# Scan phase on the vector engine: operand preparation for the next group split in two and moved into the last two levels of the current group

A Trainium2 kernel in raw Bass, reviewed for correctness before it was run.

## The reference

~~~python
import jax
import jax.numpy as jnp
from jax import lax
import numpy as np
D_MODEL = 1024
BATCH = 1
SEQ = 1024
DEPTH = 2
GRID_W = 64
CTX_LEN = 256
N_MIXERS = 2
N_ATTN_LAYERS = (DEPTH + N_MIXERS - 1) // N_MIXERS
N_RWKV_LAYERS = DEPTH // N_MIXERS
N_MOD = 6
NORM_EPS = 1e-6
N_HEADS = 16
N_KV_HEADS = 4
HEAD_DIM = D_MODEL // N_HEADS
Q_DIM = N_HEADS * HEAD_DIM
KV_DIM = N_KV_HEADS * HEAD_DIM
ROPE_THETA = 10000.0
Q_BLOCK = 128
RWKV_HEAD = 64
RWKV_HEADS = D_MODEL // RWKV_HEAD
DECAY_LORA = 64
AAA_LORA = 64
GATE_LORA = 160
GN_EPS = 64e-5
N_DIRS = 2
D_FF = 2816
CONV_W = 3
kernel_name = 'hybrid_attn_rwkv7_convffn_dit'
def rms_norm(x):
    xf = x.astype(jnp.float32)
    return (xf * lax.rsqrt(jnp.mean(xf * xf, axis=-1, keepdims=True) + NORM_EPS)).astype(x.dtype)
def modulate(x, shift, scale):
    return rms_norm(x) * (1.0 + scale) + shift
def centred_shift(x):
    xp = jnp.pad(x, ((0, 0), (1, 1), (0, 0)))
    return 0.5 * (xp[:, :-2] + xp[:, 2:])
def centred_dwconv(x, w, b):
    t = x.shape[1]
    p = CONV_W // 2
    xp = jnp.pad(x, ((0, 0), (p, p), (0, 0)))
    return sum(w[j] * xp[:, j:j + t] for j in range(CONV_W)) + b
def axial_rope_tables(n_tokens):
    rows = n_tokens // GRID_W
    row = jnp.repeat(jnp.arange(rows, dtype=jnp.float32), GRID_W)
    col = jnp.tile(jnp.arange(GRID_W, dtype=jnp.float32), rows)
    n_freq = HEAD_DIM // 4
    inv_freq = ROPE_THETA ** (-jnp.arange(n_freq, dtype=jnp.float32) / n_freq)
    ang = jnp.concatenate([row[:, None] * inv_freq, col[:, None] * inv_freq], axis=-1)
    return jnp.cos(ang), jnp.sin(ang)
def apply_rope(x, cos, sin):
    xp = x.reshape(*x.shape[:-1], HEAD_DIM // 2, 2)
    x0, x1 = xp[..., 0], xp[..., 1]
    c = cos[None, :, None, :].astype(x.dtype)
    s = sin[None, :, None, :].astype(x.dtype)
    return jnp.stack([x0 * c - x1 * s, x0 * s + x1 * c], axis=-1).reshape(x.shape)
def gqa_attend(q, k, v):
    s = jnp.einsum('bqhgd,bkhd->bhgqk', q, k).astype(jnp.float32) * (HEAD_DIM ** -0.5)
    p = jax.nn.softmax(s, axis=-1).astype(v.dtype)
    return jnp.einsum('bhgqk,bkhd->bqhgd', p, v)
def attention_mixer(h_lat, h_ctx, w_qkv, q_gain, k_gain, w_o, cos, sin, need_ctx_out):
    n_group = N_HEADS // N_KV_HEADS
    def project(h):
        b, t, _ = h.shape
        q, k, v = jnp.split(h @ w_qkv, [Q_DIM, Q_DIM + KV_DIM], axis=-1)
        q = rms_norm(q.reshape(b, t, N_HEADS, HEAD_DIM)) * q_gain
        k = rms_norm(k.reshape(b, t, N_KV_HEADS, HEAD_DIM)) * k_gain
        return q, k, v.reshape(b, t, N_KV_HEADS, HEAD_DIM)
    q_l, k_l, v_l = project(h_lat)
    q_c, k_c, v_c = project(h_ctx)
    q_l = apply_rope(q_l, cos, sin)
    k_l = apply_rope(k_l, cos, sin)
    k_all = jnp.concatenate([k_c, k_l], axis=1)
    v_all = jnp.concatenate([v_c, v_l], axis=1)
    b, s, _ = h_lat.shape
    n_blk = s // Q_BLOCK
    q_blk = jnp.moveaxis(q_l.reshape(b, n_blk, Q_BLOCK, N_KV_HEADS, n_group, HEAD_DIM), 1, 0)
    o_l = lax.map(lambda qb: gqa_attend(qb, k_all, v_all), q_blk)
    o_l = jnp.moveaxis(o_l, 0, 1).reshape(b, s, Q_DIM) @ w_o
    o_c = None
    if need_ctx_out:
        c_len = h_ctx.shape[1]
        o_c = gqa_attend(q_c.reshape(b, c_len, N_KV_HEADS, n_group, HEAD_DIM), k_c, v_c)
        o_c = o_c.reshape(b, c_len, Q_DIM) @ w_o
    return o_l, o_c
def rwkv_heads(t):
    return t.reshape(t.shape[0], t.shape[1], RWKV_HEADS, RWKV_HEAD)
def l2_normalize(x):
    xf = x.astype(jnp.float32)
    return (xf / jnp.maximum(jnp.sqrt(jnp.sum(xf * xf, axis=-1, keepdims=True)), 1e-12)).astype(x.dtype)
def wkv7_scan(state0, decay, k, v, a, b, r, reverse):
    emit = r is not None
    seq = (decay, k, v, a, b) + ((r,) if emit else ())
    xs = tuple(jnp.moveaxis(t, 1, 0) for t in seq)
    def step(S, inp):
        d_t, k_t, v_t, a_t, b_t = inp[:5]
        sa = jnp.einsum('bhvk,bhk->bhv', S, a_t)
        S = S * d_t[:, :, None, :] + sa[..., None] * b_t[:, :, None, :] + v_t[..., None] * k_t[:, :, None, :]
        y = jnp.einsum('bhvk,bhk->bhv', S, inp[5]) if emit else None
        return S, y
    S, ys = lax.scan(step, state0, xs, reverse=reverse)
    return S, (jnp.moveaxis(ys, 0, 1) if emit else None)
def rwkv7_mixer(h_lat, h_ctx, mu, w_r, w_k, w_v, w_o, decay_w0, decay_w1, decay_w2,
                aaa_a0, aaa_a1, aaa_a2, gate_g1, gate_g2, k_k, k_a, r_k, gn_w, gn_b, need_ctx_out):
    def scan_inputs(h):
        xx = centred_shift(h) - h
        xw, xk, xv, xa = (h + xx * mu[i] for i in (1, 2, 3, 4))
        k = xk @ w_k
        v = rwkv_heads(xv @ w_v)
        kk = l2_normalize(rwkv_heads(k * k_k))
        dirs = []
        for d in range(N_DIRS):
            w_log = -jax.nn.softplus(-(decay_w0[d] + jnp.tanh(xw @ decay_w1[d]) @ decay_w2[d])) - 0.5
            a = jax.nn.sigmoid(aaa_a0[d] + (xa @ aaa_a1[d]) @ aaa_a2[d])
            decay = rwkv_heads(jnp.exp(-jnp.exp(w_log)))
            k_d = rwkv_heads(k * (1.0 + (a - 1.0) * k_a))
            dirs.append((decay, k_d, -kk, kk * rwkv_heads(a)))
        return xx, v, dirs
    def receptance(h, xx):
        return rwkv_heads((h + xx * mu[0]) @ w_r)
    def readout(h, xx, r, v, dirs, y):
        b, t, _ = h.shape
        mean = jnp.mean(y, axis=-1, keepdims=True)
        var = jnp.mean(jnp.square(y - mean), axis=-1, keepdims=True)
        y_n = ((y - mean) * lax.rsqrt(var + GN_EPS)).reshape(b, t, D_MODEL).astype(h.dtype) * gn_w + gn_b
        bonus = sum(jnp.sum(r * k_d * r_k, axis=-1, keepdims=True) for (_, k_d, _, _) in dirs) * v
        g = jax.nn.sigmoid((h + xx * mu[5]) @ gate_g1) @ gate_g2
        return ((y_n + bonus.reshape(b, t, D_MODEL)) * g) @ w_o
    b = h_lat.shape[0]
    xx_c, v_c, dirs_c = scan_inputs(h_ctx)
    xx_l, v_l, dirs_l = scan_inputs(h_lat)
    r_c = receptance(h_ctx, xx_c) if need_ctx_out else None
    r_l = receptance(h_lat, xx_l)
    state0 = jnp.zeros((b, RWKV_HEADS, RWKV_HEAD, RWKV_HEAD), jnp.float32)
    ys_l, ys_c = [], []
    for d in range(N_DIRS):
        reverse = d == 1
        dec_c, kd_c, a_c, b_c = dirs_c[d]
        s_ctx, y_c = wkv7_scan(state0, dec_c, kd_c, v_c, a_c, b_c, r_c, reverse)
        dec_l, kd_l, a_l, b_l = dirs_l[d]
        _, y_l = wkv7_scan(s_ctx, dec_l, kd_l, v_l, a_l, b_l, r_l, reverse)
        ys_l.append(y_l)
        ys_c.append(y_c)
    o_l = readout(h_lat, xx_l, r_l, v_l, dirs_l, sum(ys_l))
    o_c = readout(h_ctx, xx_c, r_c, v_c, dirs_c, sum(ys_c)) if need_ctx_out else None
    return o_l, o_c
def conv_ffn(h, w_up, conv_w, conv_b, w_down):
    u = centred_dwconv(h @ w_up, conv_w, conv_b)
    gate, val = jnp.split(u, 2, axis=-1)
    return (jax.nn.silu(gate) * val) @ w_down
def setup_inputs(seed: int = 0) -> dict:
    key = jax.random.key(seed)
    ks = iter(jax.random.split(key, 40))
    D = D_MODEL
    def nrm(shape, scale):
        return jax.random.normal(next(ks), shape, jnp.float32) * scale
    def gain(shape):
        return 1.0 + nrm(shape, 0.05)
    return {
        'x': nrm((BATCH, SEQ, D), 1.0),
        'c': nrm((BATCH, D), 1.0),
        'ctx': nrm((BATCH, CTX_LEN, D), 1.0),
        'c_ctx': nrm((D,), 1.0),
        'ada_w': nrm((DEPTH, D, N_MOD * D), 0.5 * D ** -0.5),
        'ada_b': nrm((DEPTH, N_MOD * D), 0.02),
        'attn_w_qkv': nrm((N_ATTN_LAYERS, D, Q_DIM + 2 * KV_DIM), D ** -0.5),
        'attn_q_gain': gain((N_ATTN_LAYERS, HEAD_DIM)),
        'attn_k_gain': gain((N_ATTN_LAYERS, HEAD_DIM)),
        'attn_w_o': nrm((N_ATTN_LAYERS, Q_DIM, D), Q_DIM ** -0.5),
        'rwkv_mu': jax.random.uniform(next(ks), (N_RWKV_LAYERS, 6, D), jnp.float32),
        'rwkv_w_r': nrm((N_RWKV_LAYERS, D, D), D ** -0.5),
        'rwkv_w_k': nrm((N_RWKV_LAYERS, D, D), D ** -0.5),
        'rwkv_w_v': nrm((N_RWKV_LAYERS, D, D), D ** -0.5),
        'rwkv_w_o': nrm((N_RWKV_LAYERS, D, D), D ** -0.5),
        'rwkv_decay_w0': jax.random.uniform(next(ks), (N_RWKV_LAYERS, N_DIRS, D), jnp.float32, minval=-7.0, maxval=-2.0),
        'rwkv_decay_w1': nrm((N_RWKV_LAYERS, N_DIRS, D, DECAY_LORA), D ** -0.5),
        'rwkv_decay_w2': nrm((N_RWKV_LAYERS, N_DIRS, DECAY_LORA, D), 0.1 * DECAY_LORA ** -0.5),
        'rwkv_aaa_a0': nrm((N_RWKV_LAYERS, N_DIRS, D), 0.1),
        'rwkv_aaa_a1': nrm((N_RWKV_LAYERS, N_DIRS, D, AAA_LORA), D ** -0.5),
        'rwkv_aaa_a2': nrm((N_RWKV_LAYERS, N_DIRS, AAA_LORA, D), 0.1 * AAA_LORA ** -0.5),
        'rwkv_gate_g1': nrm((N_RWKV_LAYERS, D, GATE_LORA), D ** -0.5),
        'rwkv_gate_g2': nrm((N_RWKV_LAYERS, GATE_LORA, D), GATE_LORA ** -0.5),
        'rwkv_k_k': 0.85 + nrm((N_RWKV_LAYERS, D), 0.05),
        'rwkv_k_a': gain((N_RWKV_LAYERS, D)),
        'rwkv_r_k': nrm((N_RWKV_LAYERS, RWKV_HEADS, RWKV_HEAD), 0.1),
        'rwkv_gn_w': gain((N_RWKV_LAYERS, D)),
        'rwkv_gn_b': nrm((N_RWKV_LAYERS, D), 0.02),
        'ffn_w_up': nrm((DEPTH, D, 2 * D_FF), D ** -0.5),
        'ffn_conv_w': nrm((DEPTH, CONV_W, 2 * D_FF), CONV_W ** -0.5),
        'ffn_conv_b': nrm((DEPTH, 2 * D_FF), 0.02),
        'ffn_w_down': nrm((DEPTH, D_FF, D), D_FF ** -0.5),
        'final_gain': gain((D,)),
    }
def reference(x, c, ctx, c_ctx, ada_w, ada_b, attn_w_qkv, attn_q_gain, attn_k_gain, attn_w_o,
              rwkv_mu, rwkv_w_r, rwkv_w_k, rwkv_w_v, rwkv_w_o, rwkv_decay_w0, rwkv_decay_w1, rwkv_decay_w2,
              rwkv_aaa_a0, rwkv_aaa_a1, rwkv_aaa_a2, rwkv_gate_g1, rwkv_gate_g2, rwkv_k_k, rwkv_k_a, rwkv_r_k,
              rwkv_gn_w, rwkv_gn_b, ffn_w_up, ffn_conv_w, ffn_conv_b, ffn_w_down, final_gain):
    cos, sin = axial_rope_tables(x.shape[1])
    x_lat, x_ctx = x, ctx
    for i in range(DEPTH):
        ctx_out = i < DEPTH - 1
        j = i // N_MIXERS
        mod_l = (jax.nn.silu(c) @ ada_w[i] + ada_b[i])[:, None, :]
        mod_c = (jax.nn.silu(c_ctx) @ ada_w[i] + ada_b[i])[None, None, :]
        sh1_l, sc1_l, g1_l, sh2_l, sc2_l, g2_l = jnp.split(mod_l, N_MOD, axis=-1)
        sh1_c, sc1_c, g1_c, sh2_c, sc2_c, g2_c = jnp.split(mod_c, N_MOD, axis=-1)
        h_l = modulate(x_lat, sh1_l, sc1_l)
        h_c = modulate(x_ctx, sh1_c, sc1_c)
        if i % N_MIXERS == 0:
            y_l, y_c = attention_mixer(h_l, h_c, attn_w_qkv[j], attn_q_gain[j], attn_k_gain[j], attn_w_o[j],
                                       cos, sin, ctx_out)
        else:
            y_l, y_c = rwkv7_mixer(h_l, h_c, rwkv_mu[j], rwkv_w_r[j], rwkv_w_k[j], rwkv_w_v[j], rwkv_w_o[j],
                                   rwkv_decay_w0[j], rwkv_decay_w1[j], rwkv_decay_w2[j],
                                   rwkv_aaa_a0[j], rwkv_aaa_a1[j], rwkv_aaa_a2[j],
                                   rwkv_gate_g1[j], rwkv_gate_g2[j], rwkv_k_k[j], rwkv_k_a[j], rwkv_r_k[j],
                                   rwkv_gn_w[j], rwkv_gn_b[j], ctx_out)
        x_lat = x_lat + g1_l * y_l
        x_lat = x_lat + g2_l * conv_ffn(modulate(x_lat, sh2_l, sc2_l),
                                        ffn_w_up[i], ffn_conv_w[i], ffn_conv_b[i], ffn_w_down[i])
        if ctx_out:
            x_ctx = x_ctx + g1_c * y_c
            x_ctx = x_ctx + g2_c * conv_ffn(modulate(x_ctx, sh2_c, sc2_c),
                                            ffn_w_up[i], ffn_conv_w[i], ffn_conv_b[i], ffn_w_down[i])
    return rms_norm(x_lat) * final_gain
_drawn_inputs = setup_inputs
def setup_inputs(seed=0):
    import zlib
    import numpy as np
    out = dict(_drawn_inputs(seed))
    spreads = {}
    factors = {'attn_q_gain': 8.0,
     'attn_k_gain': 8.0,
     'rwkv_decay_w1': 8.0,
     'rwkv_decay_w2': 8.0,
     'rwkv_aaa_a0': 8.0,
     'rwkv_aaa_a1': 8.0,
     'rwkv_aaa_a2': 8.0,
     'rwkv_gn_w': 7.161,
     'rwkv_gn_b': 31.785,
     'ffn_conv_b': 6.805}
    for name, (base, spread) in spreads.items():
        noise = np.random.default_rng([zlib.crc32(name.encode()), seed]).standard_normal(out[name].shape)
        drawn = base * np.exp(spread * noise) if base else spread * noise
        out[name] = jnp.asarray(drawn.astype(out[name].dtype))
    for name, factor in factors.items():
        out[name] = (out[name] * factor).astype(out[name].dtype)
    return out
~~~

## The kernel before

This version passed the check below.

Parts that the change does not touch are left out, as marked.

~~~python
from contextlib import ExitStack
import concourse.bass as bass
from concourse import mybir
import numpy as np
F32 = mybir.dt.float32
ALU = mybir.AluOpType
ACT = mybir.ActivationFunctionType
AX_X = mybir.AxisListType.X
ds = bass.ds
P = 128
D = 1024
KD = D // P
TC, TL = 256, 1024
T = TC + TL
H, HKV, DH = 16, 4, 64
FF = 2816
FJ = FF // P
FH = FJ // 2
CH = 64
NU = 8
GT = 4 * CH
NGR = T // GT
NPAIR = H // 2
LEVELS = [2, 4, 8, 16, 32]
EPS, GN_EPS = 1e-6, 64e-5
DECAY = float(np.exp(-0.5))
NLEV = 11
SLICES = [(0, TC, 1), (TC, 512, 0), (TC + 512, 512, 0)]
LAT = SLICES[1:]
PADW = T + 4
def padded(t0):
    return t0 + 1 if t0 < TC else t0 + 2
VEC = {}
# ... lines 34 to 38 left out
NVEC = _at
CST = {"mean1024": 0, "mean64": 128, "sum64": 256, "swap": 384, "ident": 512, "masks": 640}
NCST = 640 + NLEV * 2 * CH
# ... lines 42 to 50 left out
def program(nc, stop, a_xT, a_cT, a_vec, a_cst, a_rope, a_adaw, a_wqk, a_wv, a_wo, a_wup, a_wdn,
# ... lines 52 to 78 left out
    k_dram = nc.dram_tensor("k_scratch", (KD, P, T), F32, kind="Internal").ap()
    n_dram = nc.dram_tensor("kk_scratch", (KD, P, T), F32, kind="Internal").ap()
    v_dram = nc.dram_tensor("v_scratch", (KD, P, T), F32, kind="Internal").ap()
    r_dram = nc.dram_tensor("r_scratch", (KD, P, T), F32, kind="Internal").ap()
    with ExitStack() as ctx:
        SB = ctx.enter_context(nc.sbuf_tensor("SB", [P, 52900], F32))
        PS = ctx.enter_context(nc.psum_tensor("PS", [P, 4096], F32))
# ... lines 86 to 90 left out
        def sem(name):
            return ctx.enter_context(nc.semaphore(name))
        def bank(b, n=1):
            return PS[:, b * 512:(b + n) * 512]
        XL = take(KD * TL)
        MOD = take(192)
        SCL = take(64)
        VECS = take(NVEC)
        CSTS = take(NCST)
        SILU = take(16)
        DER = take(48)
        WS = [take(FH * P) for _ in range(2)]
        KA = take(4)
        NEG = take(16)
        XC = take(KD * TC)
# ... lines 106 to 219 left out
        STAGES = ["start", "ada", "norm_a0", "qk", "heads", "attention", "wo", "norm_f0", "ffn0", "norm_a1", "shift",
# ... lines 221 to 337 left out
        AH = take(KD * T)
        QK = take(10 * T)
        VT = take(10 * HKV * DH)
        KDUP = take(HKV * T)
        ROPE = take(2 * T)
        at_tmp = top[0]
        WV = take(KD * HKV * DH)
        sq_at = top[0]
        top[0] = at_tmp
        SQQ = take(T)
        T1 = take(T)
        top[0] = base + KD * T + 10 * T + 10 * HKV * DH + HKV * T
        PB = [take(T) for _ in range(2)]
        PTB = take(T)
        QS = [[take(P) for _ in range(2)] for _ in range(2)]
        OS = [take(P) for _ in range(2)]
        MXN = take(4)
        RSUM = take(4)
        RINV = take(4)
# ... lines 357 to 361 left out
        FHB = take(KD * T)
        G = take(FH * T)
        UB = [take(PADW) for _ in range(2)]
        CB = [take(PADW) for _ in range(2)]
        SQf = [take(512) for _ in range(2)]
        RRf = take(512)
        HW = SB[:, base - KD * TC:base - KD * TC + T]
        top[0] = base
        HP = take(KD * PADW)
        XX = take(KD * PADW)
        MX1 = take(KD * PADW)
        HA = take(T)
        HG = take(2 * TL)
        STG = [take(T) for _ in range(2)]
        SQr = [STG[0][:, 0:512], STG[0][:, 512:1024]]
        RRr = STG[1][:, 0:512]
        KF = HP[:, 0:KD * T]
        NF = XX[:, 0:KD * T]
        top[0] = base
        YS = take(KD * TL)
        KIN = take(4 * 2 * GT)
        W2 = take(4 * P)
        TZ = take(2 * GT)
        TA = take(2 * GT)
        F1 = take(GT)
        IN = take(2 * GT)
        EX = take(2 * GT)
        XN = take(2 * GT)
        TK = take(2 * GT)
        TB = take(2 * GT)
        BH = take(4 * GT)
        BK = take(4 * GT)
        PCS = [take(NU) for _ in range(2)]
        AR = [take(2 * 2 * GT) for _ in range(2)]
        BT = [take(2 * 2 * GT) for _ in range(2)]
        AAK, ARB, ARK, GS = ([take(2 * GT) for _ in range(2)] for _ in range(4))
        VST = [take(4 * GT) for _ in range(2)]
        NB = take(4 * GT)
        GTS = take(2 * GT)
        ZS = take(4 * GT)
        MST = take(P)
        MP = take(P)
        MS = [take(2 * P) for _ in range(2)]
        WSB = take(2 * P)
        USB = take(2 * P)
        CM = STG[0][:, 0:GT]
        assert top[0] <= base + 3 * KD * PADW, top[0] - base - 3 * KD * PADW
        top[0] = base + KD * TL
        RIN = [take(3 * TL) for _ in range(2)]
        RW2 = [take(2 * P) for _ in range(2)]
        RG2 = [take(2 * P) for _ in range(2)]
        RSEL = take(64 + 20 * DH + T)
        SQY = [take(TL) for _ in range(2)]
        RTA = take(2 * TL)
        KRY = take(TL)
        RBY = take(TL)
        BVY = take(TL)
# ... lines 419 to 453 left out
        def att_pe(pe, a):
# ... lines 455 to 471 left out
            def unit(i, u, last):
# ... lines 473 to 475 left out
                hp, _ = att_cols(a, i, tt)
                nxt = None if last and u >= 2 else att_ahead(a, i, u, 2)
                left = list(range(len(pieces))) if nxt else []
                pe.wait_ge(s_pr, n + 3)
                for g, tiles in enumerate(groups):
# ... lines 481 to 488 left out
                    if left:
                        scores(*nxt, left.pop(0))
                    if g == 0 and u == 2:
                        turn_out(0, n + 2)
                while left:
# ... lines 494 to 519 left out
        def att_dve(dve, a):
# ... lines 521 to 525 left out
            def unit(i, u, last):
                tt, hh = u // 2, u % 2
                n = (i + a["it0"]) * 4 + u
                for g in range(1, len(groups), 2):
# ... lines 530 to 532 left out
                    dve.tensor_copy(PTB[:, groups[g][0] * P:groups[g][0] * P + w],
                                    PS[:, 6 * 512:6 * 512 + w]).then_inc(s_ptd, 1)
                if not (last and u >= 2):
                    row_max(*att_ahead(a, i, u, 2))
                dve.wait_ge(s_pr, n + 3)
# ... lines 538 to 548 left out
        def att_act(act, a):
# ... lines 550 to 560 left out
            def unit(i, u, last):
                n = (i + a["it0"]) * 4 + u
                for g in range(0, len(groups), 2):
# ... lines 564 to 568 left out
                    if g == 0:
                        if u == 2:
                            turned_out(i, 0)
                        if not (last and u == 3):
                            probs(*att_ahead(a, i, u, 1))
                if u == 3:
# ... lines 575 to 577 left out
        PIECES = [(0, 512), (512, 512), (1024, 256)]
# ... lines 579 to 609 left out
        QT = 10
# ... lines 611 to 717 left out
        KQ, KR = STG
# ... lines 719 to 750 left out
        STRICT, STRICT_T, INCL_T, EYE, FIRST_T = 6, 7, 8, 9, 10
        NL = len(LEVELS)
        NI = 2 * NGR
        HEADS = [slice(0, 64), slice(64, 128)]
# ... lines 755 to 785 left out
        def scan_pe(pe):
# ... lines 787 to 812 left out
            def chain_w(q, c, s):
                m, par = MS[s % 2], c % 2
                pe.wait_ge(s_St, state_count(q, c, s))
                apart(pe)
                for h in range(2):
                    for d in range(2):
                        u = scan_unit(d, s)
                        o = PS[HEADS[h], d * CH:(d + 1) * CH]
                        pe.matmul(o, AR[par][:, u * P:u * P + CH], two(m, h, d), start=True, stop=False)
                        mm = pe.matmul(o, AAK[par][:, u * CH:(u + 1) * CH], spread(VST[par])(h, u),
                                       start=False, stop=True)
                mm.then_inc(s_W, 1)
            def chain_u(q, c, s):
                it, par = q * NI + c, c % 2
                pe.wait_ge(s_Wc, it * 4 + s + 1)
                apart(pe)
                for h in range(2):
                    for d in range(2):
                        u = scan_unit(d, s)
                        mm = pe.matmul(PS[HEADS[h], P + d * CH:P + (d + 1) * CH], GS[par][:, u * CH:(u + 1) * CH],
                                       two(WSB, h, d), start=True, stop=True)
                mm.then_inc(s_U, 1)
            def chain_d(q, c, s):
                it, par = q * NI + c, c % 2
                m = MS[s % 2]
                pe.wait_ge(s_Uc, it * 4 + s + 1)
                apart(pe)
                for h in range(2):
                    for d in range(2):
                        u = scan_unit(d, s)
                        o = PS[HEADS[h], 2 * P + d * CH:2 * P + (d + 1) * CH]
                        pe.matmul(o, BT[par][:, u * CH:(u + 1) * CH], two(USB, h, d), start=True, stop=False)
                        mm = pe.matmul(o, BT[par][:, (NU + u) * CH:(NU + u + 1) * CH], spread(VST[par])(h, u),
                                       start=False, stop=True)
                mm.then_inc(s_D, 1)
# ... lines 848 to 852 left out
                for h in range(2):
                    for d in range(2):
                        u = scan_unit(d, s)
                        o = PS[HEADS[h], 512 + u * CH:512 + (u + 1) * CH]
                        pe.matmul(o, AR[par][:, u * P + CH:(u + 1) * P], two(m, h, d), start=True, stop=False)
                        pe.matmul(o, ARB[par][:, u * CH:(u + 1) * CH], two(USB, h, d), start=False, stop=False)
                        mm = pe.matmul(o, ARK[par][:, u * CH:(u + 1) * CH], spread(VST[par])(h, u),
                                       start=False, stop=True)
                if s == 3:
                    mm.then_inc(s_y, 1)
            def body(q, i):
                it, par = q * NI + i, i % 2
                c = i - 1
                if c >= 0:
                    pe.wait_ge(s_trc, (it - 1) * 2 + 2)
                    chain_w(q, c, 0)
                pe.wait_ge(s_hat, it + 2)
                apart(pe)
                per_head(s_s1, 6, stacked(AR[par], 0, P), spread(BH))
                if c >= 0:
                    chain_u(q, c, 0)
                n = CH if is_context(i) else P
                for x, b in ((2, BH), (4, BK)):
                    for h in range(2):
                        for u in range(NU):
                            o = x * 512 + u * P
                            mm = pe.matmul(PS[HEADS[h], o:o + n], spread(b)(h, u), AR[par][:, u * P:u * P + n],
                                           start=True, stop=True)
                    mm.then_inc(s_s1, 1)
                    if c >= 0:
                        if x == 2:
                            chain_d(q, c, 0)
                        else:
                            chain_w(q, c, 1)
                pe.wait_ge(s_vc, it + 1)
                apart(pe)
                turn(s_tr, BH)
                if c >= 0:
                    chain_u(q, c, 1)
                pe.wait_ge(s_m1, it + 1)
                for lv in range(NL):
                    pe.wait_ge(s_g, it * (NL + 1) + lv + 1)
                    apart(pe)
                    per_head(s_z, 4, spread(NB), stacked(GS[par]))
                    if c >= 0:
                        if lv == 0:
                            chain_d(q, c, 1)
                        elif lv == 1:
                            chain_u(q, c, 2)
                        elif lv == 2:
                            chain_w(q, c, 3)
                        elif lv == 3:
                            chain_d(q, c, 3)
                    if lv == 1 and i + 1 < NI:
                        lora(q, i + 1)
                    pe.wait_ge(s_tt, it * NL + lv + 1)
                    pe.wait_ge(s_zc, it * NL + lv + 1)
                    apart(pe)
                    per_head(s_gz, 5, stacked(GTS), spread(ZS))
                    if lv < NL - 1:
                        per_head(s_tz, 2, spread(ZS), stacked(GTS))
                    if c >= 0:
                        if lv == 0:
                            chain_w(q, c, 2)
                        elif lv == 1:
                            chain_d(q, c, 2)
                        elif lv == 2:
                            chain_u(q, c, 3)
                    if lv == 1:
                        pe.wait_ge(s_trc, it * 2 + 1)
                        apart(pe)
                        turn(s_tr, BK)
                    if lv == 3 and i + 1 < NI:
                        pe.wait_ge(s_trc, it * 2 + 2)
                        apart(pe)
                        turn(s_vt, KIN, 2 * 2 * GT)
            with pe.Fori(0, NPAIR // 2) as q:
                lora(q, 0)
                turn(s_vt, KIN, 2 * 2 * GT)
                for i in range(NI):
                    body(q, i)
                pe.wait_ge(s_trc, q * (2 * NI) + 2 * NI)
                pe.wait_ge(s_g, q * (NI * (NL + 1)) + NI * (NL + 1))
                for s in range(4):
                    chain_w(q, NI - 1, s)
                    chain_u(q, NI - 1, s)
                    chain_d(q, NI - 1, s)
        def scan_act(act):
            def tanhs(q, i):
                pair = q * 2 + i // NGR
                act.wait_ge(s_lz, q * NI + i + 1)
                apart(act)
                for d in range(2):
                    act.activation(TZ[:, d * GT:(d + 1) * GT], PS[:, 3 * 512 + d * GT:3 * 512 + (d + 1) * GT], ACT.Tanh,
                                   bias=DER[:, ds(pair + d * 8, 1)], scale=0.5)
                for d in range(2):
                    i_ = act.activation(TA[:, d * GT:(d + 1) * GT], PS[:, 6 * 512 + d * GT:6 * 512 + (d + 1) * GT],
                                        ACT.Tanh, bias=DER[:, ds(pair + 16 + d * 8, 1)], scale=0.5)
                i_.then_inc(s_th, 1)
            def powers(q, i):
                act.wait_ge(s_cum, q * NI + i + 1)
                act.activation(XN, IN, ACT.Exp, scale=DECAY)
                act.activation(EX, EX, ACT.Exp, scale=-DECAY)
                act.drain()
                act.activation(IN, IN, ACT.Exp, scale=-DECAY).then_inc(s_xp, 1)
            def values(q, i):
                act.wait_ge(s_vt, q * NI + i + 2)
                for h in range(2):
                    i_ = act.activation(own(VST[i % 2], h), bank(7)[HEADS[h]], ACT.Copy)
                i_.then_inc(s_vc, 1)
            def turned(q, i, x):
                act.wait_ge(s_tr, (q * NI + i) * 2 + x + 1)
                act.activation(BT[i % 2][:, x * 512:(x + 1) * 512], bank(7), ACT.Copy).then_inc(s_trc, 1)
            def copy_w(q, c, s):
                if c >= 0:
                    act.wait_ge(s_W, (q * NI + c) * 4 + s + 1)
                    for h in range(2):
                        i_ = act.activation(own(WSB, h), PS[HEADS[h], 0:P], ACT.Copy)
                    i_.then_inc(s_Wc, 1)
            def copy_u(q, c, s):
                if c >= 0:
                    act.wait_ge(s_U, (q * NI + c) * 4 + s + 1)
                    for h in range(2):
                        i_ = act.activation(own(USB, h), PS[HEADS[h], P:2 * P], ACT.Copy)
                    i_.then_inc(s_Uc, 1)
            with act.Fori(0, NPAIR // 2) as q:
                tanhs(q, 0)
                values(q, 0)
                powers(q, 0)
                for i in range(NI):
                    c = i - 1
                    copy_w(q, c, 0)
                    copy_u(q, c, 0)
                    copy_w(q, c, 1)
                    turned(q, i, 0)
                    copy_u(q, c, 1)
                    copy_w(q, c, 2)
                    copy_u(q, c, 2)
                    if i + 1 < NI:
                        tanhs(q, i + 1)
                    turned(q, i, 1)
                    copy_w(q, c, 3)
                    copy_u(q, c, 3)
                    if i + 1 < NI:
                        powers(q, i + 1)
                        values(q, i + 1)
                for s in range(4):
                    copy_w(q, NI - 1, s)
                    copy_u(q, NI - 1, s)
        def scan_pool(pool):
            with pool.Fori(0, NPAIR // 2) as q:
                for i in range(NI):
                    it = q * NI + i
                    pool.wait_ge(s_kin, it * 112 + 112)
                    pool.wait_ge(s_cum, it + 1)
                    apart(pool)
                    ka = 2 * (i // NGR)
                    pool.tensor_scalar(TK, TA, KA[:, ka:ka + 1], KA[:, ka + 1:ka + 2], ALU.mult, ALU.add)
                    pool.tensor_scalar(TB, TA, 0.5, 0.5, ALU.mult, ALU.add)
                    pool.drain()
                    pool.tensor_tensor(TK, TK, KIN[:, 0:2 * GT], ALU.mult)
                    pool.tensor_tensor(TB, TB, KIN[:, 2 * GT:4 * GT], ALU.mult).then_inc(s_kd, 1)
        def scan_dve(dve):
            def sums(q, i):
                dve.wait_ge(s_th, q * NI + i + 1)
                dve.tensor_scalar(TZ, TZ, 0.5, 0.5, ALU.mult, ALU.add)
                dve.drain()
                sg = [TZ[:, 0:GT], TZ[:, GT:2 * GT]]
                i0, i1, e0, e1 = IN[:, 0:GT], IN[:, GT:2 * GT], EX[:, 0:GT], EX[:, GT:2 * GT]
                dve.tensor_tensor_scan(i0, CM, sg[0], 0.0, ALU.mult, ALU.add)
                dve.tensor_tensor_scan(F1, CM, sg[1], 0.0, ALU.mult, ALU.add)
                dve.drain()
                dve.tensor_tensor(e0, i0, sg[0], ALU.subtract)
                dve.tensor_tensor(units(e1), units(F1)[:, :, CH - 1:CH].broadcast_to([P, 4, CH]), units(F1), ALU.subtract)
                dve.drain()
                dve.tensor_tensor(i1, e1, sg[1], ALU.add).then_inc(s_cum, 1)
            def hats(q, i):
                par = i % 2
                dve.wait_ge(s_kd, q * NI + i + 2)
                dve.wait_ge(s_xp, q * NI + i + 1)
                for h in range(2):
                    dve.tensor_tensor(own(BH, h), TB[HEADS[h]], XN[HEADS[h]], ALU.mult)
                    dve.tensor_tensor(own(BK, h), TK[HEADS[h]], XN[HEADS[h]], ALU.mult)
                ar = AR[par].rearrange("p (u x t) -> p u x t", u=NU, x=2)
                if not is_context(i):
                    dve.wait_ge(s_rin, latent_before(q, i) * 32 + 32)
                    dve.tensor_tensor(ar[:, :, 1, :], units(KIN[:, 6 * GT:8 * GT]), units(IN), ALU.mult)
                dve.tensor_copy(PCS[par][:, 0:4], units(IN)[:, 0:4, CH - 1])
                dve.tensor_copy(PCS[par][:, 4:8], units(IN)[:, 4:8, 0])
                dve.scalar_tensor_tensor(ar[:, :, 0, :], units(KIN[:, 2 * GT:4 * GT]), -1.0, units(EX), ALU.mult, ALU.mult
                                         ).then_inc(s_hat, 1)
            def zero_state(c):
                if is_context(c):
                    dve.memset(MST, 0.0)
                    dve.memset(MS[0], 0.0).then_inc(s_St, 1)
                    dve.drain()
            def chain(q, c, s):
                if c < 0:
                    return
                nxt = MS[(s + 1) % 2]
                pc = [PCS[c % 2][:, scan_unit(d, s):scan_unit(d, s) + 1] for d in range(2)]
                for d in range(2):
                    dve.tensor_scalar(MP[:, d * CH:(d + 1) * CH], MST[:, d * CH:(d + 1) * CH], pc[d], None, ALU.mult)
                dve.drain()
                dve.wait_ge(s_D, (q * NI + c) * 4 + s + 1)
                for d in range(2):
                    dve.scalar_tensor_tensor(MST[:, d * CH:(d + 1) * CH], PS[:, 2 * P + d * CH:2 * P + (d + 1) * CH],
                                             pc[d], MP[:, d * CH:(d + 1) * CH], ALU.mult, ALU.add)
                dve.drain()
                for h in range(2):
                    i_ = dve.tensor_copy(own(nxt, h), MST[HEADS[h]])
                i_.then_inc(s_St, 1)
                dve.drain()
            def add_y(q, c):
                if c < 0 or is_context(c):
                    return
                dve.wait_ge(s_y, latent_before(q, c) + 1)
                g = c % NGR
                for d, t0 in enumerate(((g - 1) * GT, (4 - g) * GT)):
                    ys = YS[:, ds((q * 2 + c // NGR) * TL + t0, GT)]
                    i_ = dve.tensor_tensor(ys, ys, PS[:, 512 + d * GT:512 + (d + 1) * GT], ALU.add)
                i_.then_inc(s_yc, 1)
                dve.drain()
            def middle(q, i):
                it, par, c = q * NI + i, i % 2, i - 1
                gs = GS[par]
                dve.wait_ge(s_s1, it * 3 + 1)
                for h in range(2):
                    dve.tensor_tensor(dct(own(NB, h)), dct(bank(6)[HEADS[h]]), mask_half(STRICT, h), ALU.mult)
                dve.tensor_tensor(dct(GTS), dct(bank(6)), mask_all(FIRST_T), ALU.mult)
                dve.wait_ge(s_s1, it * 3 + 2)
                s1 = PS[:, 2 * 512:4 * 512].rearrange("p (d c x t) -> p d c x t", d=2, c=4, x=2)
                s2 = PS[:, 4 * 512:6 * 512].rearrange("p (d c x t) -> p d c x t", d=2, c=4, x=2)
                dve.tensor_tensor(dct(gs), s1[:, :, :, 0, :], mask_all(0), ALU.mult)
                dve.drain()
                dve.tensor_tensor(dct(gs), dct(gs), mask_all(EYE), ALU.add).then_inc(s_g, 1)
                dve.tensor_tensor(dct(GTS), dct(GTS), mask_all(EYE), ALU.add).then_inc(s_tt, 1)
                if not is_context(i):
                    dve.tensor_tensor(dct(ARB[par]), s1[:, :, :, 1, :], mask_all(INCL_T), ALU.mult)
                chain(q, c, 0)
                dve.wait_ge(s_s1, it * 3 + 3)
                i_ = dve.tensor_tensor(dct(AAK[par]), s2[:, :, :, 0, :], mask_all(STRICT_T), ALU.mult)
                if not is_context(i):
                    i_ = dve.tensor_tensor(dct(ARK[par]), s2[:, :, :, 1, :], mask_all(INCL_T), ALU.mult)
                i_.then_inc(s_m1, 1)
                for lv in range(NL):
                    dve.wait_ge(s_z, it * NL + lv + 1)
                    for h in range(2):
                        i_ = dve.tensor_tensor(dct(own(ZS, h)), dct(bank(4)[HEADS[h]]), mask_half(lv + 1, h), ALU.mult)
                    i_.then_inc(s_zc, 1)
                    if lv == 0:
                        chain(q, c, 1)
                    if lv == 3:
                        chain(q, c, 3)
                        if i:
                            zero_state(i)
                    dve.wait_ge(s_gz, it * NL + lv + 1)
                    dve.tensor_tensor(gs, gs, bank(5), ALU.add).then_inc(s_g, 1)
                    if lv < NL - 1:
                        dve.wait_ge(s_tz, it * (NL - 1) + lv + 1)
                        dve.tensor_tensor(GTS, GTS, bank(2), ALU.add).then_inc(s_tt, 1)
                    if lv == 1:
                        chain(q, c, 2)
                    if lv == 2 and i + 1 < NI:
                        sums(q, i + 1)
                    if lv == 3:
                        add_y(q, c)
            with dve.Fori(0, NPAIR // 2) as q:
                zero_state(0)
                dve.wait_ge(s_kd, q * NI + 1)
                for x in range(2):
                    dve.tensor_copy(KA[:, 2 * x:2 * x + 1], DER[:, ds(q * 2 + 32 + x, 1)])
                    dve.tensor_copy(KA[:, 2 * x + 1:2 * x + 2], DER[:, ds(q * 2 + 40 + x, 1)])
                sums(q, 0)
                hats(q, 0)
                for i in range(NI):
                    middle(q, i)
                    if i + 1 < NI:
                        hats(q, i + 1)
                for s in range(4):
                    chain(q, NI - 1, s)
                add_y(q, NI - 1)
        HALVES = [(0, 512), (512, 512)]
        def ys(p):
            return YS[:, p * TL:(p + 1) * TL]
        def centre_pe(pe):
            def turn(p):
                for h in range(2):
                    for c in range(TL // CH):
                        o = p % 2 * 1024 + c * CH
                        mm = pe.matmul(PS[HEADS[h], o:o + CH], YS[:, p * TL + c * CH:p * TL + (c + 1) * CH],
                                       CSTS[:, CST["ident"] + h * CH:CST["ident"] + (h + 1) * CH], start=True, stop=True)
                mm.then_inc(s_yt, 1)
            def variance(p):
                pe.wait_ge(s_ysq, p + 1)
                for c, w in HALVES:
                    mm = pe.matmul(PS[0:H, 3072 + c:3072 + c + w], RSEL[:, 18 - 2 * p:18 - 2 * p + H], SQY[p % 2][:, c:c + w],
                                   start=p == 0, stop=p == NPAIR - 1)
                mm.then_inc(s_yv, 1)
            pe.wait_ge(s_hp, 3)
            turn(0)
            for p in range(NPAIR):
                if p + 1 < NPAIR:
                    if p:
                        pe.wait_ge(s_yf, p)
                    turn(p + 1)
                pe.wait_ge(s_yf, p + 1)
                if p:
                    pe.wait_ge(s_yd, p)
                for c, w in HALVES:
                    mm = pe.matmul(PS[:, 2048 + c:2048 + c + w], cst("mean64"), ys(p)[:, c:c + w], start=True, stop=True)
                mm.then_inc(s_ym, 1)
                if p:
                    variance(p - 1)
            variance(NPAIR - 1)
        def centre_act(act):
            def copy(p):
                act.wait_ge(s_yt, p + 1)
                act.activation(ys(p), PS[:, p % 2 * 1024:p % 2 * 1024 + TL], ACT.Copy).then_inc(s_yf, 1)
            copy(0)
            for p in range(NPAIR):
                if p + 1 < NPAIR:
                    copy(p + 1)
                act.wait_ge(s_yd, p + 1)
                if p >= 2:
                    act.wait_ge(s_yv, p - 1)
                act.activation(SQY[p % 2], ys(p), ACT.Square).then_inc(s_ysq, 1)
            act.wait_ge(s_yv, NPAIR)
            act.activation(head_rows(RSEL, KD)[:, 0:TL], PS[0:H, 3072:4096], ACT.Sqrt, bias=NEG[0:H, 2:3]).then_inc(s_yr, 1)
        def centre_dve(dve):
            head_selectors(dve, RSEL, "mean64")
            for p in range(NPAIR):
                dve.wait_ge(s_ym, p + 1)
                dve.tensor_tensor(ys(p), ys(p), PS[:, 2048:3072], ALU.subtract).then_inc(s_yd, 1)
            dve.wait_ge(s_yr, 1)
            rows = head_rows(RSEL, KD)[:, 0:TL]
            dve.reciprocal(rows, rows)
        def read_loads(sp):
            for p in range(NPAIR):
                if p >= 2:
                    sp.wait_ge(s_gg, p - 1)
                for x, dram in enumerate((k_dram, r_dram, v_dram)):
                    sp.dma_start(RIN[p % 2][:, x * TL:(x + 1) * TL], dram[p, :, TC:T]).then_inc(s_r3, 16)
                sp.dma_start(RW2[p % 2], a_lora2[p, :, 2 * P:4 * P]).then_inc(s_r3, 16)
                sp.dma_start(RG2[p % 2], a_g2[p]).then_inc(s_r3, 16)
                sp.wait_ge(s_r3, 80 * (p + 1))
        def read_pool(pool):
            for p in range(NPAIR):
                pool.wait_ge(s_r3, 80 * (p + 1))
                if p:
                    pool.wait_ge(s_rb, p)
                pool.tensor_tensor(KRY, RIN[p % 2][:, 0:TL], RIN[p % 2][:, TL:2 * TL], ALU.mult).then_inc(s_kr, 1)
        def read_pe(pe):
            def outer(p):
                pe.wait_ge(s_r3, 80 * (p + 1))
                if p:
                    pe.wait_ge(s_ta, p)
                for d in range(2):
                    for c, w in HALVES:
                        mm = pe.matmul(PS[:, d * TL + c:d * TL + c + w], RW2[p % 2][:, d * P:(d + 1) * P],
                                       HA[:, TC + c:TC + c + w], start=True, stop=True)
                mm.then_inc(s_lo, 1)
            outer(0)
            for p in range(NPAIR):
                if p:
                    pe.wait_ge(s_bu, p)
                for c, w in HALVES:
                    mm = pe.matmul(PS[:, 2048 + c:2048 + c + w], RSEL[0:H, 64 + p * P:64 + (p + 1) * P],
                                   head_rows(RSEL, KD)[:, c:c + w], start=True, stop=True)
                mm.then_inc(s_fs, 1)
                if p:
                    pe.wait_ge(s_gg, p)
                for c, w in HALVES:
                    for kt in range(2):
                        mm = pe.matmul(PS[:, 3072 + c:3072 + c + w], RG2[p % 2][:, kt * P:(kt + 1) * P],
                                       HG[:, kt * TL + c:kt * TL + c + w], start=kt == 0, stop=kt == 1)
                mm.then_inc(s_gs, 1)
                if p + 1 < NPAIR:
                    outer(p + 1)
                pe.wait_ge(s_rb, p + 1)
                pe.wait_ge(s_fu, p + 1)
                for c, w in HALVES:
                    mm = pe.matmul(PS[:, 2048 + c:2048 + c + w], cst("sum64"), RBY[:, c:c + w], start=True, stop=True)
                mm.then_inc(s_bs, 1)
        def read_act(act):
            for p in range(NPAIR):
                act.wait_ge(s_lo, p + 1)
                if p:
                    act.wait_ge(s_rb, p)
                for d in range(2):
                    i_ = act.activation(RTA[:, d * TL:(d + 1) * TL], PS[:, d * TL:(d + 1) * TL], ACT.Tanh,
                                        bias=DER[:, 16 + d * 8 + p:17 + d * 8 + p], scale=0.5)
                i_.then_inc(s_ta, 1)
        def read_dve(dve):
            t0, t1 = RTA[:, 0:TL], RTA[:, TL:2 * TL]
            for p in range(NPAIR):
                y = ys(p)
                dve.wait_ge(s_fs, p + 1)
                dve.tensor_tensor(y, y, PS[:, 2048:3072], ALU.mult).then_inc(s_fu, 1)
                dve.wait_ge(s_ta, p + 1)
                dve.tensor_tensor(t0, t0, t1, ALU.add)
                dve.drain()
                dve.tensor_scalar(t0, t0, DER[:, 32 + p:33 + p], NEG[:, 8 + p:9 + p], ALU.mult, ALU.add)
                dve.drain()
                dve.wait_ge(s_kr, p + 1)
                dve.scalar_tensor_tensor(RBY, t0, vec("r_k", p), KRY, ALU.mult, ALU.mult).then_inc(s_rb, 1)
                dve.tensor_scalar(y, y, vec("gn_w", p), vec("gn_b", p), ALU.mult, ALU.add)
                dve.wait_ge(s_bs, p + 1)
                dve.tensor_tensor(BVY, RIN[p % 2][:, 2 * TL:3 * TL], PS[:, 2048:3072], ALU.mult).then_inc(s_bu, 1)
                dve.drain()
                dve.tensor_tensor(y, y, BVY, ALU.add)
                dve.drain()
                dve.wait_ge(s_gs, p + 1)
                dve.tensor_tensor(y, y, PS[:, 3072:4096], ALU.mult).then_inc(s_gg, 1)
        def ada_loads(sp):
            AW = [SB[:, base + x * 4096:base + (x + 1) * 4096] for x in range(2)]
            for s in range(2):
                sp.dma_start(AW[s], a_adaw[s]).then_inc(s_adaw[s], 16)
            with sp.Fori(1, 12) as i:
                for s in range(2):
                    sp.wait_ge(s_adap, 2 * i + s - 1)
                    sp.dma_start(AW[s], a_adaw[ds(2 * i + s, 1)].rearrange("o p q -> (o p) q")).then_inc(s_adaw[s], 16)
        ADR = [SB[:, base + 8192 + x * 512:base + 8192 + (x + 1) * 512] for x in range(2)]
        def ada_pe(pe):
            pe.sem_inc(s_adat, 2)
            pe.wait_ge(s_silu, 1)
            with pe.Fori(0, 12) as i:
                for s in range(2):
                    aw = SB[:, base + s * 4096:base + (s + 1) * 4096]
                    pe.wait_ge(s_adaw[s], i * 16 + 16)
                    pe.wait_ge(s_adac, 2 * i + s + 1)
                    for k in range(KD):
                        mm = pe.matmul(PS[0:2, s * 512:(s + 1) * 512], SILU[:, 2 * k:2 * k + 2],
                                       aw[:, k * 512:(k + 1) * 512], start=k == 0, stop=k == KD - 1)
                    mm.then_inc(s_adap, 1)
                for s in range(2):
                    pe.wait_ge(s_adac, 2 * i + s + 3)
                    pe.wait_ge(s_adam, 2 * i + s + 1)
                    apart(pe)
# ... lines 1292 to 1687 left out
STOP = "norm_end"
# ... lines 1689 to 1756 left out
Q_COLS = H * DH + HKV * DH
def kernel(**inputs):
# ... lines 1759 to 1764 left out
    for n, a in enumerate(layout(**{k: _np.asarray(v) for k, v in inputs.items()})):
        a = _np.ascontiguousarray(a)
        arrays[f"in_{n}_dram"] = a
        args.append(nc.dram_tensor(f"in_{n}_dram", a.shape, _mybir.dt.from_np(a.dtype), kind="ExternalInput").ap())
    args.append(nc.dram_tensor("out_dram", (P, KD, TL), F32, kind="ExternalOutput").ap())
# ... lines 1770 to 1774 left out
~~~

## The change

The scan's vector-engine program prepared all operands of group `i + 1` in one block, `hats`, after `middle(q, i)` had finished. This version splits it into `hats_bk`, which fills `BH` and `BK`, and `hats_ar`, which fills `AR` and `PCS` and signals `s_hat`. `hats_bk` runs at the end of level 3, and `hats_ar` runs in level 4 between the `ZS` masks and the wait on `s_gz`. Vector work then fills the time spent waiting for the tensor engine, and the next group's products can start earlier.

~~~diff
--- before.py
+++ after.py
@@ -1025,15 +1025,16 @@
                 dve.tensor_tensor(e0, i0, sg[0], ALU.subtract)
                 dve.tensor_tensor(units(e1), units(F1)[:, :, CH - 1:CH].broadcast_to([P, 4, CH]), units(F1), ALU.subtract)
                 dve.drain()
                 dve.tensor_tensor(i1, e1, sg[1], ALU.add).then_inc(s_cum, 1)
-            def hats(q, i):
-                par = i % 2
+            def hats_bk(q, i):
                 dve.wait_ge(s_kd, q * NI + i + 2)
                 dve.wait_ge(s_xp, q * NI + i + 1)
                 for h in range(2):
                     dve.tensor_tensor(own(BH, h), TB[HEADS[h]], XN[HEADS[h]], ALU.mult)
                     dve.tensor_tensor(own(BK, h), TK[HEADS[h]], XN[HEADS[h]], ALU.mult)
+            def hats_ar(q, i):
+                par = i % 2
                 ar = AR[par].rearrange("p (u x t) -> p u x t", u=NU, x=2)
                 if not is_context(i):
                     dve.wait_ge(s_rin, latent_before(q, i) * 32 + 32)
                     dve.tensor_tensor(ar[:, :, 1, :], units(KIN[:, 6 * GT:8 * GT]), units(IN), ALU.mult)
@@ -1099,8 +1100,10 @@
                     dve.wait_ge(s_z, it * NL + lv + 1)
                     for h in range(2):
                         i_ = dve.tensor_tensor(dct(own(ZS, h)), dct(bank(4)[HEADS[h]]), mask_half(lv + 1, h), ALU.mult)
                     i_.then_inc(s_zc, 1)
+                    if lv == NL - 1 and i + 1 < NI:
+                        hats_ar(q, i + 1)
                     if lv == 0:
                         chain(q, c, 1)
                     if lv == 3:
                         chain(q, c, 3)
@@ -1116,20 +1119,21 @@
                     if lv == 2 and i + 1 < NI:
                         sums(q, i + 1)
                     if lv == 3:
                         add_y(q, c)
+                        if i + 1 < NI:
+                            hats_bk(q, i + 1)
             with dve.Fori(0, NPAIR // 2) as q:
                 zero_state(0)
                 dve.wait_ge(s_kd, q * NI + 1)
                 for x in range(2):
                     dve.tensor_copy(KA[:, 2 * x:2 * x + 1], DER[:, ds(q * 2 + 32 + x, 1)])
                     dve.tensor_copy(KA[:, 2 * x + 1:2 * x + 2], DER[:, ds(q * 2 + 40 + x, 1)])
                 sums(q, 0)
-                hats(q, 0)
+                hats_bk(q, 0)
+                hats_ar(q, 0)
                 for i in range(NI):
                     middle(q, i)
-                    if i + 1 < NI:
-                        hats(q, i + 1)
                 for s in range(4):
                     chain(q, NI - 1, s)
                 add_y(q, NI - 1)
         HALVES = [(0, 512), (512, 512)]
~~~

## The check

The check is the build for the chip, then a run in the instruction-level simulator with its race detector on. The run must end, and the outputs must be finite and agree with the reference within bounds. The ways it can end:

A. it passes
B. a data race: two accesses to the same memory (SBUF, PSUM or DRAM) that nothing orders, a PSUM bank conflict among them
C. a semaphore race: a wait that different increments can meet, or an increment or clear that is not ordered with a wait and can change what the wait sees
D. deadlock or hang: instructions wait on each other for ever, whether the build finds the cycle, the simulator stops, or the run times out
E. NaN or inf turns up in an output or on the way
F. wrong values: finite, but they differ from the reference by more than the check allows
G. a read of memory that was never written or still holds another tile's data, or an access out of bounds
H. the build refuses the kernel: no space, an operand or instruction that the hardware rules do not allow, or a check of the builder such as low-precision accumulation
I. the chip stops the program with an error

## The review, before the run

Constants: NGR = 5, NI = 10, NL = 5, so levels run 0 to 4 and `s_g` rises by 6 per group.

**What `s_hat` used to promise (least trust).**
- Before, `hats(q, i+1)` followed all of `middle(q, i)`. `s_hat` therefore also meant that level 4's `dve.tensor_tensor(gs, gs, bank(5), ALU.add).then_inc(s_g, 1)` had finished.
- Now `hats_ar(q, i + 1)` sits ahead of `dve.wait_ge(s_gz, ...)` at level 4. The `s_hat` increment precedes that final add in the DVE stream and no longer covers it.

Take i = 1, c = 0, in `body(q, 1)`. The PE meets these waits:
- `s_trc >= (it-1)*2+2` comes from ACT's `turned(q, 0, 1)`, fed by the `BK` turn at level 1.
- `s_St` in `chain_w(q, 0, 0)` counts DVE state writes made at level 3 or earlier.
- `s_hat >= it+2` is now met before the last `gs` add.
- `s_Wc` in `chain_u(q, 0, 0)` is ACT's copy of a PE result. The ACT waits ahead of it (`s_cum`, `s_vt`, `s_W`) do not reach that add either.

`chain_u` then reads `GS[par][:, u * CH:(u + 1) * CH]`, the buffer the DVE add writes. The body's first `s_g` wait comes later, at `it * (NL + 1) + lv + 1`. The tail after the loop does wait for `NI * (NL + 1)` on `s_g`; the body has no counterpart. This pair on `GS` has no order, and it recurs for every i from 1 to 9.

**Bank 5, same cause.**
- The level 4 add reads `bank(5)`.
- In the next body the `(4, BK)` products write `4*512 + u*128`. Units 4 to 7 fall at columns 2560 to 3071, which is bank 5.
- The waits before them (`s_hat`, `s_Wc`, `s_Uc`) do not cover the DVE read. The Trainium skill's "PSUM — Partial Sum Buffer" page treats a TensorE write overlapping a VectorE read of one bank and quadrant as an error.

In time, the DVE add probably starts straight after `hats_ar`, while the PE still has the `per_head(s_s1, 6, ...)` products to do. Values may well come out right. A detector that works from ordering will still report the pair.

**Checked and found safe.**
- `BH`/`BK` overwritten at the end of level 3: the last PE reads are `turn(s_tr, BH)` and `turn(s_tr, BK)` at level 1. DVE has since waited for later PE results (`s_z` at levels 2 and 3).
- `AR[(i+1)%2]` is also the buffer of c = i-1. Its last reads are `chain_w(q, c, 3)` at level 2 and the output products in `chain_d(q, c, 3)` at level 3. The `s_z` wait of level 4 follows both.
- `PCS[(i+1)%2]`: `chain(q, c, 3)` reads it earlier on DVE, with drains between.
- `IN`, `EX`, `XN`: `hats_bk` waits for `s_xp`, and `hats_ar` comes later on the same engine. The next writer of `IN` and `EX` is `sums(q, i+2)`, later still; `XN` is next written by ACT's `powers(q, i+2)`, which waits for the `s_cum` raised there.
- `TK`, `TB`: `s_kd` is waited. Pool's next write needs the next `s_cum`.
- `KIN`: `s_hat` still fires on the last reader, so a reload guarded by it is as safe as before.
- Counts: one `s_hat` per group, as before. Group 0 uses the same order outside the loop.

**Deadlock.**
- `hats_bk` needs ACT's `powers(q, i+1)`, which follows `copy_u(q, c, 3)`. That needs `chain_u(q, c, 3)` at PE level 2, and `s_cum` from DVE level 2. Both precede the new wait.
- Pool needs the same `s_cum` plus loads that do not appear to depend on level 4.
- `s_zc` is raised before `hats_ar`, so the PE can finish level 4. No cycle is visible.

**Numerics, shapes and space:** the instructions and allocations are the same, so no new build refusal or unwritten read is expected.

Chances: A 7%, B 85%, C 2%, D 2%, E 0.5%, F 2.5%, G 0.5%, H 0.3%, I 0.2%.
Forecast: B.

## The result

The version failed with a data race.

~~~text
RaceCondition: Single-core race (core 0)
READ(SB) without proper synchronization with prior op WRITE(SB) which is DVE instruction #1197, but this READ is only synchronized with DVE instructions through #1196.
Prior Instruction I-13051 : DVE TensorTensor wait:S[join_outer_ready]>=R[DVE_tmp_13034] out=[dt.float32@SB_set+39854:[[52900, 128], [1, 512]]] in=[dt.float32@SB_set+39854:[[52900, 128], [1, 512]], dt.float32@PS_set+2560:[[4096, 128], [1, 512]]] op=AluOpType.add  update:S[inverse_grown]++1
Current Instruction I-5591 :  PE Matmult out=[dt.float32@PS_set+128:[[4096, 64], [1, 64]]] in=[dt.float32@SB_set+46254:[[52900, 128], [1, 64]], dt.float32@SB_set+39854:[[52900, 128], [1, 64]]] start_tensor_calc=True stop_tensor_calc=True tile_size=(128, 64) tile_position=(0, 0) 
~~~

## The repair

A later version passed the same check. Against the failing version:

~~~diff
--- before.py
+++ after.py
@@ -864,18 +864,19 @@
                 it, par = q * NI + i, i % 2
                 c = i - 1
                 if c >= 0:
                     pe.wait_ge(s_trc, (it - 1) * 2 + 2)
                     chain_w(q, c, 0)
                 pe.wait_ge(s_hat, it + 2)
                 apart(pe)
                 per_head(s_s1, 6, stacked(AR[par], 0, P), spread(BH))
                 if c >= 0:
+                    pe.wait_ge(s_g, it * (NL + 1))
                     chain_u(q, c, 0)
                 n = CH if is_context(i) else P
                 for x, b in ((2, BH), (4, BK)):
                     for h in range(2):
                         for u in range(NU):
                             o = x * 512 + u * P
                             mm = pe.matmul(PS[HEADS[h], o:o + n], spread(b)(h, u), AR[par][:, u * P:u * P + n],
                                            start=True, stop=True)
                     mm.then_inc(s_s1, 1)
~~~

## Why

**The fault.** The change moves the increment of `s_hat` ahead of the last write to `GS`.

- Before, `hats(q, i + 1)` ran after the whole of `middle(q, i)`. Its `.then_inc(s_hat, 1)` followed every DVE write that `middle(q, i)` makes.
- Now `hats_ar(q, i + 1)` stands under `if lv == NL - 1 and i + 1 < NI:`. That is before `dve.wait_ge(s_gz, it * NL + lv + 1)` and `dve.tensor_tensor(gs, gs, bank(5), ALU.add).then_inc(s_g, 1)` of the same level.
- `s_hat` therefore no longer covers that add.

**Why nothing else covers it.** `s_g` rises 6 times per group: once at the EYE add and once per level 0 to 4. The PE waits in a body run from `it * (NL + 1) + 1` to `it * (NL + 1) + 5`, so no wait there covers the sixth. In the next body the first such wait stands at level 0, after `chain_u(q, c, 0)` has read `GS[par]`. The waits ahead of that read are `s_trc`, `s_St`, `s_hat` and `s_Wc`. None needs the level 4 add.

**Matching the message.**

- The prior instruction is an add with a 512-column output in SB and an input at PS column 2560, the start of bank 5. It waits on one semaphore and updates another, as the `gs` add does.
- The current one writes PS column 128, which is `P + d * CH` with d = 0. It reads SB columns 46254 and 39854.
- From `GS[0]` to `WSB` the takes add up to 1024 + 2048 + 1024 + 512 + 1024 + 128 + 128 + 512 = 6400, and 46254 - 6400 = 39854. If `take` adds no padding, the buffer is `GS[0]`, so c is even.
- At level 4 the last DVE operation before the add is the `scalar_tensor_tensor` that raises `s_hat`. "Only synchronized with DVE instructions through #1196", against a write that is #1197, fits that gap of one.

**The repair.** Its only line is `pe.wait_ge(s_g, it * (NL + 1))` before `chain_u(q, c, 0)`. The value 6·it is reached exactly when the previous group's level 4 add has completed; for q = 0, i = 1 it is 6. Once `s_hat`, for which the PE has already waited, has been raised, the DVE add needs only `s_gz`, which the PE raises in the previous body, so the wait makes no cycle.

This is a cure. It orders the real write before the real read and leaves both halves of the moved preparation where they were.

The wait also stands before the `(4, BK)` products, whose units 4 to 7 write bank 5 (columns 2560 to 3071), so it orders them after the add's read of that bank. The products left ahead of it, `chain_w(q, c, 0)` and `per_head(s_s1, 6, ...)`, go to banks 0 and 6, which the add does not touch. For i = 0 no such wait is needed: in later trips of the outer loop the tail's `s_g` wait, which reaches `NI * (NL + 1)` per trip, already covers group 9.

Moving `hats_bk` to level 3 plays no part: the repaired version keeps it there and passed.

**Not settled.** The message gives neither the trip nor `s`. Unit 0 fits `chain_u` at s = 0, but `scan_unit` is left out. The bank 5 pair was never reported, since the run stopped at the `GS` pair. Returning `hats_ar` to after the add would also restore the order, at the cost of the overlap (not run).

## On a chip

Yes, whenever the PE gets there first: `chain_u` would read `GS` without all of the last level's update and give wrong values, as the code shows, and the `(4, BK)` products meeting the add in bank 5 would be the collision that the Trainium skill's "PSUM — Partial Sum Buffer" page says raises an error and corrupts data. Which engine arrives first on a chip is not shown.

## The review in hindsight

The forecast was right, and so was its cause. The deciding step was to ask what `s_hat` had promised by its position: "The `s_hat` increment precedes that final add in the DVE stream and no longer covers it." The review then listed each wait the PE meets before `chain_u` and found that none reached the add. The reported pair is the named one, a PE read of `GS` against the DVE add. The contrast with the tail, which does wait for `NI * (NL + 1)` on `s_g`, pointed to the missing wait that the repair supplies.

One small inaccuracy: the safe list can be read as putting both last reads of `BH` and `BK` at level 1, but `turn(s_tr, BH)` stands before the level loop. The conclusion holds either way. The bank 5 conflict it added is sound from the column arithmetic, but no run reported it.

## What to carry to other kernels

When an instruction that raises a semaphore is moved earlier in its engine's stream, list every write and read it now jumps over, and find for each one another wait that covers it. A semaphore named for one buffer may also have been guarding others by program order alone. Count the increments per trip against the highest value the consumer waits for: here there were six on `s_g` per group, and each body's own waits stopped at the fifth. Do the same count for PSUM banks that the jumped-over instruction reads.
